# A change to a kernel

A Trainium2 kernel in raw Bass. Each change is traced through the code before it is run; then its result is given, and at the end why.

## The inputs

From the reference program:

~~~python
D_MODEL = 2048
BATCH = 1
SEQ = 256
DEPTH = 2
HEAD_DIM = 128
EPS = 1e-6
DN_QK_HEADS = 8
DN_V_HEADS = 16
DN_DK = 128
DN_DV = 128
DN_CONV = 4
DN_CHUNK = 64
SW_HEADS = 8
SW_PATTERNS = ((128, 1), (512, 4), (2048, 16))
SW_GROUPS = 3
SW_BLOCK = 128
ROPE_THETA = 500000.0
ROPE_DIM = HEAD_DIM // 4
SC_WIDTH = 3072
SC_CONV = 3
A_Q = DN_QK_HEADS * DN_DK
A_K = DN_QK_HEADS * DN_DK
A_V = DN_V_HEADS * DN_DV
A_Z = A_V
B_Q = SW_GROUPS * SW_HEADS * HEAD_DIM
B_K = SW_HEADS * HEAD_DIM
B_V = SW_HEADS * HEAD_DIM
B_Z = B_V
HYB_IN = A_Q + A_K + A_V + A_Z + 2 * DN_V_HEADS + B_Q + B_K + B_V + B_Z
HYB_MIX = A_V + B_V
N_EVEN = (DEPTH + 1) // 2
N_ODD = DEPTH // 2
DEPTH_2 = 1
SSM_WIDTH = D_MODEL // 2
SSM_GROUP = 16
SSM_GROUPS = SSM_WIDTH // SSM_GROUP
SSM_STATE = 64
DT_MIN = 0.001
DT_MAX = 0.1
ATTN_HEADS = 8
ATTN_WIDTH = ATTN_HEADS * HEAD_DIM
MOBA_BLOCK = 256
MOBA_TOPK = 3
Q_BLOCK = 128
REL_BUCKETS = 32
REL_MAX_DIST = 128
D_FF = 4 * D_MODEL
N_MOD = 6
NEG_INF = -1e30
def setup_inputs(seed=0):
    out = dict(first_inputs(seed))
    for name, value in second_inputs(seed + 1).items():
        if name != "x":
            out[name + "_2"] = value
    return out
def setup_inputs(seed=0):
    import zlib
    import numpy as np
    out = dict(_drawn_inputs(seed))
    spreads = {}
    factors = {'rel_bias_2': 3.609,
     'norm_mix_g_2': 8.0,
     'ssm_a_re_2': 64.0,
     'ssm_a_im_2': 64.0,
     'ssm_log_dt_2': 64.0,
     'ssm_b_re_2': 64.0,
     'ssm_b_im_2': 64.0,
     'ssm_c_re_2': 64.0,
     'ssm_c_im_2': 64.0,
     'w_glu_2': 2.712,
     'b_glu_2': 61.92,
     'norm_mlp_g_2': 6.132,
     'norm_final_g_2': 7.811}
    for name, (base, spread) in spreads.items():
        noise = np.random.default_rng([zlib.crc32(name.encode()), seed]).standard_normal(out[name].shape)
        drawn = base * np.exp(spread * noise) if base else spread * noise
        out[name] = __import__('jax').numpy.asarray(drawn.astype(out[name].dtype))
    for name, factor in factors.items():
        out[name] = (out[name] * factor).astype(out[name].dtype)
    return out
~~~

## The kernel

This version passes the check below. Parts that the changes do not touch are left out, as marked.

~~~python
import math
import numpy as np
import concourse.bass as bass
from concourse import mybir
P = 128
T = 256
D = 2048
KC = D // P
EPS = 1e-6
NEG = -1e30
F32 = mybir.dt.float32
F32R = mybir.dt.float32r
# ... lines 13 to 16 left out
V_HEADS = 16
# ... lines 18 to 26 left out
SLAB_N = 4
SLAB = SLAB_K * SLAB_N * P
# ... lines 29 to 34 stand in the diff
N_HYB = QK_HEADS * HYB_GROUPS_PER_HEAD
OUT_A_K, OUT_B_K = 16, 8
# ... lines 37 to 46 left out
CONST_WIDTHS = [
    ("ident", 128), ("upper", 128), ("ones", 128),
# ... lines 49 to 55 stand in the diff
    at, out = 0, {}
    for name, w in widths:
# ... lines 58 to 68 left out
def program(nc, stack, ins, out_d):
    base0 = 16512
    top = [base0]
    named = [0]
    def place(name, shape, dt=F32):
        n = 4
        for s in shape[1:]:
            n *= s
        n = (n + 31) // 32 * 32
        t = nc.alloc_sbuf_tensor_at(name, list(shape), dt, offset=top[0])
        top[0] += n
        assert top[0] <= 229368, (name, top[0])
        return t
# ... lines 82 to 85 left out
    xs = place("xs", [P, KC, 2 * T], F32R)
# ... lines 87 to 94 left out
    rn = place("rn", [P, 8])
    mhalf = place("mhalf", [P, 8])
    dnh = place("dnh", [P, 8])
    hid_at = top[0]
# ... lines 99 to 115 left out
    ident, upper, ones = C("ident"), C("upper"), C("ones")
    top[0] = arena + 16384
# ... lines 118 to 120 left out
    top[0] = arena
    hyc = place("hyc", [P, HYC_N])
    def H(name):
        at, w = HYC[name]
        return hyc[:, at:at + w]
    cb = place("cb", [P, 4, 4 + T])
    qkv = place("qkv", [P, 4, T])
# ... lines 128 to 132 left out
    gB = place("gB", [P, 4, P])
    eg = place("eg", [P, 2, P])
# ... lines 135 to 141 stand in the diff
    Xm = place("Xm", [P, 4, 64])
    vn0 = place("vn0", [P, 2, P])
# ... lines 144 to 147 left out
    gsel = place("gsel", [P, 4])
    gcum = place("gcum", [P, V_HEADS, 2])
    gnat = place("gnat", [P, V_HEADS, 2])
    ngcum = place("ngcum", [P, V_HEADS, 2])
    beta = place("beta", [P, V_HEADS, 2])
    bhalf = place("bhalf", [P, V_HEADS, 2])
    bexp = place("bexp", [P, V_HEADS, 2])
# ... lines 155 to 161 stand in the diff
    vnat = place("vnat", [P, T])
    bzs = place("bzs", [P, T])
    bth = place("bth", [P, T])
    yb = place("yb", [P, T])
# ... lines 166 to 174 stand in the diff
    uu = place("uu", [P, 4, T])
    pc = place("pc", [P, 4, 2 + T])
    yv = place("yv", [P, 4, T])
    sth = place("sth", [P, 4, T])
    sc_end = top[0]
    top[0] = x_at - 4 * (4 * SLAB + 512)
    ada_at = top[0]
# ... lines 182 to 184 left out
    top[0] = arena2
# ... lines 186 to 203 left out
    top[0] = hid_at
# ... lines 205 to 211 left out
    top[0] = hid_at + 24 * 2 * T * 4
# ... lines 213 to 225 left out
    top[0] = second
# ... lines 227 to 229 left out
    top[0] = hid_at + 24 * 2 * T * 4
# ... lines 231 to 240 left out
    top[0] = toep_at
    ATT_BUFS = ((qvs, mSb, mPT, mvn, my, msm), (place("qvs1", [P, 2, T]), place("mSb1", [P, 384]),
                place("mPT1", [P, 384]), place("mvn1", [P, T]), place("my1", [P, T]), place("msm1", [P, 8])))
    top[0] = second
# ... lines 245 to 249 left out
    def sem(name):
        return stack.enter_context(nc.semaphore(name))
    G = [stack.enter_context(nc.psum_tensor(f"gemm{n}", [P, 512], F32)) for n in range(4)]
    ps0, ps1, ps2, ps3 = [stack.enter_context(nc.psum_tensor(f"side{n}", [P, 512], F32)) for n in range(4)]
# ... lines 254 to 265 left out
    norm_sq, norm_sum, norm_var, norm_rn, norm_bc = (sem("norm_" + n) for n in ("sq", "sum", "var", "rn", "bc"))
    norm_y, norm_hi, xs_ready = sem("norm_y"), sem("norm_hi"), sem("xs_ready")
    dve_step, act_step, pool_step = sem("dve_step"), sem("act_step"), sem("pool_step")
    setup = sem("setup")
    Z = {}
    def S(name):
        if name not in Z:
            Z[name] = sem(name)
        return Z[name]
    def wait_lo(eng, q, slot):
        wait(eng, lo_ready[slot], q + 1)
    def walk(q0, nslabs, split, hook=None, slot0=0, pool=POOL_REST, after=None):
        for sl in range(nslabs):
            nxt = sl + AHEAD
            split(q0 + nxt // RING, nxt % RING, pool if after is None or nxt < nslabs else after)
            if hook is not None:
                hook(slot0 + 2 * sl)
                hook(slot0 + 2 * sl + 1)
    Q_OUTA = N_HYB * 2
# ... lines 285 to 301 left out
    G_MRG = G_QKV + 2
    G_WO = G_MRG + 12
# ... lines 304 to 315 stand in the diff
    ADA_2 = {2 * m: m for m in range(8)}
    ADA_3 = {3 * (m // 2) + m % 2: m for m in range(8)}
# ... lines 318 to 326 left out
    def four(ap):
        return ap.unsqueeze(1).to_broadcast([P, 4, ap.shape[1]])
    block = stack.enter_context(nc.Block())
    @block.sync
    def _(sp):
# ... lines 332 to 341 left out
        sp.dma_start(wab_at[:], ins["wab"]).then_inc(loads["hyb"], 16)
# ... lines 343 to 390 left out
    def _(pe):
        mm = nc.tensor.matmul
        def group(g, q0, nslabs, rhs, ready, hook=None, slot0=0):
            for sl in range(nslabs):
# ... lines 395 to 398 left out
                for n in range(SLAB_N):
                    if sl == 0:
                        wait(pe, bank_freed, 4 * g + n - 3)
                    for k in range(SLAB_K):
# ... lines 403 to 406 left out
                        mm(G[n][:, :], wh[:, slot, at:at + P], xk, start=first, stop=False,
                           skip_group_check=True)
                        op = mm(G[n][:, T:2 * T], wl[:, slot, at:at + P], xk[:, 0:T], start=False, stop=last,
                                skip_group_check=True)
# ... lines 411 to 423 left out
        def norm(n):
            wait(pe, norm_sq, SQ_BEFORE[n] + 4)
            for j in range(4):
                for c in range(2):
                    op = mm(ps0[:, c:c + 1], norm_bufs[n][0][:, j, c * P:(c + 1) * P], ones[:, 0:1],
                            start=(j == 0 and c == 0), stop=(j == 3), skip_group_check=True)
# ... lines 430 to 454 stand in the diff
                pe.wait_ge(S("d_sq"), it + 1)
                for a in range(2):
                    for c in range(2):
                        op = mm(ps0[:, 2 * a + c:2 * a + c + 1], sqq[:, a, c * P:(c + 1) * P], ones[:, 0:1],
                                start=True, stop=True)
                op.then_inc(S("p_norm"), 1)
# ... lines 461 to 477 stand in the diff
                pe.wait_ge(S("a_eg"), it + 1)
                for c in range(2):
                    nc.tensor.transpose(ps0[:, c * P:(c + 1) * P], qkv[:, 1, c * P:(c + 1) * P], ident)
                for j in range(4):
                    op = nc.tensor.transpose(ps1[:, j * P:(j + 1) * P],
                                             qkv[:, 2 + j // 2, (j % 2) * P:(j % 2 + 1) * P], ident)
                op.then_inc(S("p_nat"), 1)
            elif s == 4:
                pe.wait_ge(S("d_A"), it + 1)
                for j in range(4):
                    op = nc.tensor.transpose(ps2[:, j * P:(j + 1) * P], gB[:, j, :], ident)
                op.then_inc(S("p_AT"), 1)
            elif s < 23:
                lv, part = (s - 5) // 3 + 1, (s - 5) % 3
                b = 1 << lv
                if part == 0:
# ... lines 494 to 499 stand in the diff
                    op.then_inc(S("p_X"), 1)
                elif part == 1:
# ... lines 502 to 504 left out
                    for j in range(4):
                        op = mm(ps0[:, 256 + j * 64:256 + (j + 1) * 64], Em[:, j, :], Xm[:, j, :], start=True, stop=True)
# ... lines 507 to 539 left out
            elif s == 27:
                pe.wait_ge(S("a_o"), it + 1)
                for j in range(4):
                    op = mm(ps2[:, j:j + 1], sqo[:, j, :], ones[:, 0:1], start=True, stop=True)
                op.then_inc(S("p_osum"), 1)
# ... lines 545 to 576 stand in the diff
                pe.wait_ge(S("b_p"), it + 1)
                for j in range(3):
                    op = nc.tensor.transpose(ps3[:, j * P:(j + 1) * P], Pb[:, j * P:(j + 1) * P], ident)
                op.then_inc(S("bp_pt"), 1)
            elif k == 7:
                pe.wait_ge(S("b_pt"), it + 1)
                mm(ps3[:, 0:T], vnat[:, 0:P], PT[:, 0:T], start=True, stop=False, skip_group_check=True)
                mm(ps3[:, P:T], vnat[:, P:T], PT[:, T:T + P], start=False, stop=True,
                   skip_group_check=True).then_inc(S("bp_o"), 1)
        def heads(it):
            def hook(slot):
                if slot in DELTA_AT:
                    delta(DELTA_AT[slot], it)
                if slot in ATTN_AT:
                    attn(ATTN_AT[slot], it)
            return hook
# ... lines 593 to 595 left out
        for gi in range(3):
            group(gi, 2 * gi, 8, xs_of, xs_wait(0), lambda slot: gates(GATE_PE.get(slot)), 16 * gi)
# ... lines 598 to 606 left out
        for gi in range(3):
# ... lines 608 to 635 left out
        def ssm(j):
            def hook(slot):
# ... lines 638 to 664 left out
        mm(ps0[0:8, :], rel_sb[:, :], L("onehot")[0:32, :], start=True, stop=True).then_inc(S("tp_set"), 1)
# ... lines 666 to 668 left out
        for n in range(4):
            if n >= 1:
                pe.wait_ge(S("t_set"), n + 1)
            mm(ps0[:, :], L("flip"), toep[:, 2 * n:2 * n + 2, :], start=True, stop=True).then_inc(S("tp_set"), 1)
# ... lines 673 to 723 left out
    def _(act):
        A = nc.scalar.activation
        steps = [0]
        def link(op):
            steps[0] += 1
            op.then_inc(act_step, 1)
            act.wait_ge(act_step, steps[0])
# ... lines 731 to 733 left out
        def split(q, slot, _):
# ... lines 735 to 737 left out
            A(wh[:, slot, :], raw[:, slot, :], ACT.Copy).then_inc(hi_ready, 1)
        def evac(g, q_end):
            for n in range(SLAB_N):
# ... lines 741 to 745 left out
                A(tmp[:, n, :], G[n][:, T:2 * T], ACT.Copy).then_inc(tmp_ready, 1)
        def norm(n, m=None):
# ... lines 748 to 753 left out
            for q in range(4):
                act.wait_ge(norm_y, 4 * m + q + 1)
                o = xs[:, 4 * q:4 * q + 4, 0:T]
                if shift_of(n) is None:
                    A(o, y[:, :, :], ACT.Copy).then_inc(norm_hi, 1)
# ... lines 759 to 763 left out
        for slot in range(AHEAD):
            split(0, slot, POOL_ALL)
        norm(0, 0)
# ... lines 767 to 783 stand in the diff
            if slot == 26:
                act.wait_ge(S("d_conv"), h + 1)
                A(th[:, :, :], qkv[:, :, :], ACT.Tanh, scale=0.5).then_inc(S("a_tanh"), 1)
            elif slot == 30:
                act.wait_ge(S("d_silu"), h + 1)
                A(sqq[:, 0:2, :], qkv[:, 0:2, :], ACT.Square).then_inc(S("d_sq"), 1)
        def delta(s, it):
# ... lines 791 to 802 left out
            elif s == 3:
                act.wait_ge(S("p_nat"), it + 1)
                for j in range(4):
                    v, c = j // 2, j % 2
                    A(kb[:, j, :], ps0[:, c * P:(c + 1) * P], ACT.Copy, scale=bexp[:, 2 * it + v, c:c + 1])
                    A(rhsv[:, j, :], ps1[:, j * P:(j + 1) * P], ACT.Copy, scale=bhalf[:, 2 * it + v, c:c + 1])
# ... lines 809 to 814 stand in the diff
                A(Em[:, :, :], ps1[:, :], ACT.Copy).then_inc(S("a_E"), 1)
            elif s == 23:
                act.wait_ge(S("p_v0"), it + 1)
                A(vn0[:, :, :], ps2[:, 0:2 * P], ACT.Copy)
                A(wTn[:, :, :], ps2[:, 2 * P:4 * P], ACT.Copy, scale=-1.0).then_inc(S("a_v0"), 1)
            elif s == 26:
                act.wait_ge(S("p_o"), it + 1)
                A(osb[:, :, :], ps1[:, :], ACT.Copy)
                A(sqo[:, :, :], ps1[:, :], ACT.Square).then_inc(S("a_o"), 1)
            elif s == 28:
                act.wait_ge(S("ya"), it + 1)
                A(hid[:, bass.ds(2 * it, 2), 0:T], yh[:, :, :].rearrange("p j i -> p (j i)"), ACT.Copy
                  ).then_inc(S("ya_hi"), 1)
        def attn(k, it):
# ... lines 829 to 838 stand in the diff
                  accum_out=smx[:, 3:4]).then_inc(S("ba_e"), 1)
            elif k == 6:
                act.wait_ge(S("bp_pt"), it + 1)
                A(PT[:, :], ps3[:, 0:384], ACT.Copy).then_inc(S("b_pt"), 1)
            elif k == 7:
                act.wait_ge(S("yb"), it + 1)
                A(hid[:, 16 + it, 0:T], yb[:, :], ACT.Copy).then_inc(S("yb_hi"), 1)
        def heads(it):
            def hook(slot):
                if slot in DELTA_AT:
                    delta(DELTA_AT[slot], it)
                if slot in ATTN_AT:
                    attn(ATTN_AT[slot], it)
# ... lines 852 to 858 stand in the diff
            conv(slot, 0)
        def both(h):
            before = heads(h - 1)
            def hook(slot):
                before(slot)
                conv(slot, h)
            return hook
        hyb(0, first_head)
# ... lines 867 to 873 stand in the diff
                act.dma_start(x[:], ins["x"]).then_inc(loads["xback"], 16)
            evac(G_OUTA + gi, Q_OUTA + 2 * gi + 2)
        with act.Fori(0, 4) as i:
            walk(Q_OUTB + i, 4, split)
# ... lines 878 to 880 left out
        with act.Fori(0, N_SC_ITER) as j:
# ... lines 882 to 887 left out
            A(hid[:, bass.ds(4 * j, 4), 0:T], yv[:, :, :], ACT.Copy).then_inc(S("sc_hi"), 1)
# ... lines 889 to 906 left out
        def ssm(j):
            def hook(slot):
                if slot == 0:
                    A(bs[:, 0, :], bb1[:, bass.ds(j * P, P)], ACT.Copy)
                    A(bs[:, 1, :], bb2[:, bass.ds(j * P, P)], ACT.Copy).then_inc(S("m_bs"), 1)
# ... lines 912 to 918 left out
        with act.Fori(0, SSM_CHUNKS) as j:
# ... lines 920 to 926 left out
            A(hid2[:, 16 + j, 0:T], uT[:, j, :], ACT.Copy).then_inc(S("m_hi"), 1)
        for i in range(2):
# ... lines 929 to 935 left out
            A(hid2[:, 4 * i:4 * i + 4, 0:T], uT[:, 4 * i:4 * i + 4, :], ACT.Copy).then_inc(S("glu_hi"), 1)
# ... lines 937 to 955 left out
        with act.Fori(0, B_HEADS // 2) as pair:
            for s in range(2):
                h, qv = 2 * pair + s, ATT_BUFS[s][0]
                A(qv[:, 0, :], att[:, 3 * h, :], ACT.Copy, scale=DK_SCALE)
                A(qv[:, 1, :], att[:, 3 * h + 2, :], ACT.Copy).then_inc(S("t_qv"), 1)
# ... lines 961 to 968 left out
            for s in range(2):
                h, pt = 2 * pair + s, ATT_BUFS[s][2]
                act.wait_ge(S("tp_pt"), h + 1)
                A(pt[:, :], ATT_BANKS[s][2][:, 0:384], ACT.Copy).then_inc(S("t_pt"), 1)
            for s in range(2):
                h, yh_ = 2 * pair + s, ATT_BUFS[s][4]
                act.wait_ge(S("t_y"), h + 1)
                A(hid2[:, 8 + h, 0:T], yh_[:, :], ACT.Copy).then_inc(S("t_hi"), 1)
        with act.Fori(0, 4) as i:
# ... lines 978 to 989 left out
            A(hid2[:, bass.ds(16 + 4 * i, 4), 0:T], macc[:, :, :], ACT.Copy).then_inc(S("mrg_hi"), 1)
# ... lines 991 to 994 left out
        with act.Fori(0, FF_QUARTERS) as c:
            with act.Fori(0, 4) as i:
# ... lines 997 to 999 left out
                A(hid2[:, bass.ds(4 * i, 4), 0:T], mt[:, :, :], ACT.Copy).then_inc(S("ff_hi"), 1)
# ... lines 1001 to 1004 left out
    def _(pool):
        def split(q, slot, mine):
# ... lines 1007 to 1011 left out
            nc.gpsimd.tensor_tensor(wl[:, slot, :], raw[:, slot, :], wh[:, slot, :].bitcast(F32),
                                    ALU.subtract).then_inc(lo_ready[slot], 1)
        def norm(n):
            pool.wait_ge(norm_var, n + 1)
            nc.gpsimd.tensor_tensor(rn[:, 0:2], nrm[:, 0:2], mhalf[:, 0:2], ALU.pow).then_inc(norm_rn, 1)
        def heads(it):
# ... lines 1018 to 1024 stand in the diff
                elif s == 27:
                    pool.wait_ge(S("d_onrm"), it + 1)
# ... lines 1027 to 1047 stand in the diff
        norm(1)
        with pool.Fori(0, 48) as i:
            walk(Q_SC + i, 4, split)
        with pool.Fori(0, 12) as i:
            walk(Q_SCOUT + i, 4, split)
# ... lines 1053 to 1056 left out
        def tables(j):
            def hook(slot):
# ... lines 1059 to 1088 left out
    def _(dve):
        tt, ts, stt = nc.vector.tensor_tensor, nc.vector.tensor_scalar, nc.vector.scalar_tensor_tensor
        steps = [0]
        def link(op):
            steps[0] += 1
            op.then_inc(dve_step, 1)
            dve.wait_ge(dve_step, steps[0])
# ... lines 1096 to 1098 left out
        def split(q, slot, pools):
# ... lines 1100 to 1104 left out
            tt(wl[:, slot, :], raw[:, slot, :], wh[:, slot, :].bitcast(F32), ALU.subtract).then_inc(lo_ready[slot], 1)
# ... lines 1106 to 1108 left out
        def added(g):
            dve.wait_ge(bank_freed, 4 * g + 4)
# ... lines 1111 to 1117 left out
        def norm(n, m, w, into=None):
# ... lines 1119 to 1126 left out
            ts(nrm[:, 0:2], ps0[:, 0:2], 1.0 / D, EPS, ALU.mult, ALU.add).then_inc(norm_var, 1)
# ... lines 1128 to 1168 left out
        def hc(t):
            return t[:, :, :].rearrange("p h c -> p c h")
# ... lines 1171 to 1202 stand in the diff
            if slot in TAP_AT:
                tap = TAP_AT[slot]
                if tap == 0:
                    added(3 * h)
# ... lines 1207 to 1217 left out
            elif slot == 28:
                dve.wait_ge(S("a_tanh"), h + 1)
                stt(qkv[:, :, :], th[:, :, :], 1.0, qkv[:, :, :], ALU.add, ALU.mult).then_inc(S("d_silu"), 1)
        def delta(s, it):
            if s == 0:
                dve.wait_ge(S("p_norm"), it + 1)
                ts(nrm[:, 0:4], ps0[:, 0:4], 4 * EPS, None, ALU.add).then_inc(S("d_nrm"), 1)
                dve.wait_ge(S("a_z"), it + 1)
                stt(zs[:, :, :], th[:, 2:4, :], 1.0, zz[:, :, :], ALU.add, ALU.mult)
            elif s == 1:
                dve.wait_ge(S("p_bc"), it + 1)
                stt(qkv[:, 0, :], qkv[:, 0, :], DK_SCALE, ps0[:, 0:T], ALU.mult, ALU.mult)
                tt(qkv[:, 1, :], qkv[:, 1, :], ps0[:, T:2 * T], ALU.mult).then_inc(S("d_qk"), 1)
                pv = ps1[:, :].rearrange("p (j i) -> p j i", j=4)
                tt(gA[:, :, :], pv, four(H("mask_t")), ALU.add)
                tt(gB[:, :, :], pv, four(H("mask_s")), ALU.add).then_inc(S("d_gm"), 1)
            elif s == 2:
                dve.wait_ge(S("p_kk"), it + 1)
# ... lines 1236 to 1254 stand in the diff
                b = 1 << lv
                if part == 0:
                    dve.wait_ge(S("p_X"), 6 * it + lv)
                    mask = H("levels")[:, (lv - 1) * 64:lv * 64]
                    tt(Xm[:, :, :], ps0[:, 0:256].rearrange("p (j i) -> p j i", j=4), four(mask), ALU.mult
                       ).then_inc(S("d_X"), 1)
                elif part == 1:
                    dve.wait_ge(S("p_DX"), 6 * it + lv)
                    left = Dm[:, :, :].rearrange("p j (m two b) -> p j m two b", two=2, b=b)[:, :, :, 0, :]
                    pv = ps0[:, 256:512].rearrange("p (j m b) -> p j m b", j=4, b=b)
                    tt(left, pv, left, ALU.add).then_inc(S("d_D"), 1)
# ... lines 1266 to 1273 left out
            elif s == 27:
                dve.wait_ge(S("p_osum"), it + 1)
                ts(nrm[:, 4:8], ps2[:, 0:4], 1.0 / P, EPS, ALU.mult, ALU.add).then_inc(S("d_onrm"), 1)
            elif s == 28:
                dve.wait_ge(S("p_obc"), it + 1)
                yf = yh[:, :, :].rearrange("p j i -> p (j i)")
                link(stt(yf, osb[:, :, :].rearrange("p j i -> p (j i)"), dnh[:, 0:1], ps2[:, :], ALU.mult, ALU.mult))
                tt(yf, yf, zs[:, :, :].rearrange("p v i -> p (v i)"), ALU.mult).then_inc(S("ya"), 1)
                dve.wait_ge(S("ya_hi"), it + 1)
                yv2 = yh[:, :, :].rearrange("p (v c) i -> p v (c i)", v=2)
# ... lines 1284 to 1317 stand in the diff
                dve.wait_ge(S("b_p2"), 2 * it + 1)
                tt(Pb[:, :], Pb[:, :], Sb[:, 2, :], ALU.add).then_inc(S("b_p2"), 1)
# ... lines 1320 to 1322 left out
            elif k == 7:
                dve.wait_ge(S("bp_o"), it + 1)
                stt(yb[:, :], ps3[:, 0:T], 0.5, bzs[:, :], ALU.mult, ALU.mult).then_inc(S("yb"), 1)
# ... lines 1326 to 1328 left out
        def heads(it):
            def hook(slot):
                if slot in DELTA_AT:
                    delta(DELTA_AT[slot], it)
                if slot in ATTN_AT:
                    attn(ATTN_AT[slot], it)
# ... lines 1335 to 1341 stand in the diff
                           (zz[:, n, :] if n < 2 else bb[:, n - 2, :]) if gi == 1 else bb[:, n + 2, :])
                    add(g, n, out)
        def first_head(slot):
            gates(GATE_DVE.get(slot))
            conv(slot, 0)
        def both(h):
            before = heads(h - 1)
            def hook(slot):
                before(slot)
                conv(slot, h)
            return hook
        hyb(0, first_head)
        dve.wait_ge(loads["hyb"], 32)
        with dve.Fori(1, QK_HEADS) as h:
            restart()
# ... lines 1357 to 1363 stand in the diff
                ts(smx[:, 0:1], smx[:, 0:1], 0.0, None, ALU.mult).then_inc(S("first_done"), 1)
# ... lines 1365 to 1367 left out
        with dve.Fori(0, 4) as i:
            restart()
            walk(Q_OUTB + i, 4, split)
# ... lines 1371 to 1385 left out
        def ada(g, m):
            dve.wait_ge(ada_in[m % ADA_RING], 16 * (2 * g + m // ADA_RING + 1))
            for k in range(2):
# ... lines 1389 to 1393 left out
                else:
                    stt(aacc[:, :], src, w, aacc[:, :], ALU.mult, ALU.add).then_inc(S("ada_used"), 1)
                    dve.wait_ge(S("ada_used"), 8 * g + m + 1)
        def beside(g, at, first=0):
            def hook(slot):
# ... lines 1399 to 1401 left out
        def ada_out(g):
            dve.wait_ge(S("ada_sum"), g + 1)
            tt(mod[:, bass.ds(4 * g, 4)], ps2[:, 0:4], V("b_ada", 4 * g, 4), ALU.add).then_inc(S("ada_mod"), 1)
        with dve.Fori(0, N_SC_ITER) as j:
            restart()
            for gi in range(4):
# ... lines 1408 to 1425 left out
                elif gi == 3:
                    dve.wait_ge(S("sca_t"), j + 1)
                    link(stt(cc[:, :, :], sth[:, :, :], 1.0, cc[:, :, :], ALU.add, ALU.mult))
                    stt(yv[:, :, :], yv[:, :, :], 0.5, cc[:, :, :], ALU.mult, ALU.mult).then_inc(S("sc_y"), 1)
# ... lines 1430 to 1435 left out
        R = [trg[:, r, :] for r in range(8)]
# ... lines 1437 to 1473 left out
        with dve.Fori(0, 4) as i:
# ... lines 1475 to 1479 left out
            tt(x[:, bass.ds(4 * i, 4), :], x[:, bass.ds(4 * i, 4), :], uu[:, :, :], ALU.add).then_inc(x_ready, 1)
# ... lines 1481 to 1550 left out
        def ssm(j):
            def hook(slot):
# ... lines 1553 to 1574 left out
        with dve.Fori(0, SSM_CHUNKS) as j:
# ... lines 1576 to 1581 left out
            stt(yt[:, :], uT[:, j, :], V("ssm_d", j, 1), ps2[:, 0:T], ALU.mult, ALU.add).then_inc(S("m_y"), 1)
# ... lines 1583 to 1605 left out
        tt(bvec[:, :], ps0[0:8, :], L("negrow")[0:8, :], ALU.add).then_inc(S("t_set"), 1)
# ... lines 1607 to 1681 left out
        with dve.Fori(0, FF_QUARTERS) as c:
            restart()
            link(nc.vector.memset(macc[:, :, :], 0.0))
            with dve.Fori(0, 4) as i:
# ... lines 1686 to 1690 left out
                stt(mt[:, :, :], fx[:, :, :], 0.0, fx[:, :, :], ALU.max, ALU.mult).then_inc(S("ff"), 1)
# ... lines 1692 to 1700 left out
def _pad_cols(a, n=P):
    out = np.zeros((n, a.shape[1]), np.float32)
    out[:a.shape[0]] = a
    return out
def constant_tables():
# ... lines 1706 to 1714 left out
    nm0 = -((r // 2 == c // 2) & (r == c + 1)).astype(f)
# ... lines 1716 to 1718 left out
    for window, dil in ((128, 1), (512, 4), (2048, 16)):
        rel = q - k
        ok = (rel >= 0) & (rel % dil == 0) & (rel <= window)
        m = np.where(ok, 0.0, NEG).astype(f)
        blocks += [m[0:P, 0:P], m[P:, 0:P], m[P:, P:]]
    half = 16
# ... lines 1725 to 1739 stand in the diff
    nf = np.maximum(n, 1).astype(f)
    large = 16 + (np.log(nf / f(16)) / f(math.log(128 / 16)) * f(16)).astype(np.int32)
    bucket = np.where(n < 16, n, np.minimum(large, 31))
    onehot = ((np.arange(32)[:, None] == bucket[None, :]) & (rel >= 0)[None, :]).astype(f)
    negrow = np.tile(np.where(rel >= 0, 0.0, NEG).astype(f)[None, :], (8, 1))
    top = (i < 64)
# ... lines 1746 to 1754 left out
        out.append(np.ascontiguousarray(np.concatenate([tabs[name] for name, _ in widths], 1), dtype=f))
# ... lines 1756 to 1763 left out
def lay_out(i):
# ... lines 1765 to 1768 left out
    for h in range(QK_HEADS):
        qkv = [h, 8 + h, 16 + 2 * h, 17 + 2 * h]
# ... lines 1771 to 1837 left out
~~~

## The check

Each version is built for the chip and then run in the instruction-level simulator with its race detector on. The run must end, and the outputs must be finite and agree with the reference within bounds. A version can fail by a data race, a semaphore race, a deadlock, NaN or inf, wrong values, a read of memory that it has not written, or a refusal by the build. The simulator fills memory that was never written with NaN and refuses most reads of bytes that still belong to an earlier tile. The race detector takes semaphore waits and drains, with what follows from them, as order. Queue order serves between TensorE's matmuls and transposes, except in the row-tile case below; on another engine it does not order a compute instruction's write after an earlier compute instruction's read, whatever the distance. It also counts as data races, when nothing orders them, two engines on one PSUM bank and 32-partition quadrant, reads included; two matmuls from different row tiles of one tiling mode into one bank and quadrant; and two Pool instructions in which different Q7 cores both read or both write the same 16 partitions, the cores being counted from each operand's start partition. A wait on an engine's compute instruction covers its earlier compute instructions. Most reads of SBUF or PSUM bytes last written under another tensor's name are refused, padding included.

## Change 1, to the kernel above

~~~diff
--- before.py
+++ after.py
@@ -29,6 +29,7 @@
 RING = 4
 AHEAD = 3
 POOL_ALL = (0, 1, 2, 3)
+POOL_NONE = ()
 POOL_REST = (1, 3)
 KSLABS = KC // SLAB_K
 HYB_GROUPS_PER_HEAD = 3
@@ -49,7 +50,7 @@
 ]
 HYB_CONST_WIDTHS = [
     ("mask_t", 128), ("mask_s", 128), ("nm0", 128), ("nm0t", 128), ("levels", 6 * 64),
-    ("att_mask", 3 * 384), ("cos", 256), ("sin", 256), ("rot", 32),
+    ("att_mask", 3 * 384), ("cos", 256), ("sin", 256), ("sel", 32),
 ]
 LATE_CONST_WIDTHS = [("flip", 128), ("onehot", 512), ("negrow", 512), ("emask", 8), ("sgn", 1), ("nsgn", 1)]
 def offsets(widths):
@@ -135,7 +136,6 @@
     kb = place("kb", [P, 4, P])
     kd = place("kd", [P, 2, P])
     rhsv = place("rhsv", [P, 4, P])
-    wab_off = top[0]
     AT = place("AT", [P, 4, P])
     Dm = place("Dm", [P, 4, P])
     Em = place("Em", [P, 4, P])
@@ -155,7 +155,7 @@
     kdecf = place("kdecf", [P, V_HEADS, 2])
     gt = place("gt", [P, 6, 2 * V_HEADS])
     bb = place("bb", [P, 6, T])
-    rb = place("rb", [32, 2, T])
+    rb = nc.alloc_sbuf_tensor_at("rb", [32, 4, T], F32, offset=top[0])
     Sb = place("Sb", [P, PATTERNS, 384])
     Pb = place("Pb", [P, 384])
     PT = place("PT", [P, 384])
@@ -166,9 +166,10 @@
     smx = place("smx", [P, 8])
     osb, sqo = AT, Dm
     yh = kb
-    wab_at = nc.alloc_sbuf_tensor_at("wab", [P, KC, 32], F32, offset=wab_off)
-    wabh = nc.alloc_sbuf_tensor_at("wabh", [P, KC, 32], F32R, offset=wab_off + 2048)
-    wabl = nc.alloc_sbuf_tensor_at("wabl", [P, KC, 32], F32R, offset=wab_off + 4096)
+    gates_at = hid_at + 8 * 2 * T * 4
+    wab2 = nc.alloc_sbuf_tensor_at("wab2", [P, KC, P], F32R, offset=gates_at)
+    wab_at = nc.alloc_sbuf_tensor_at("wab", [P, KC, 32], F32, offset=gates_at + KC * P * 4)
+    gsum = nc.alloc_sbuf_tensor_at("gsum", [64, 2 * T], F32, offset=gates_at + KC * (P + 32) * 4)
     top[0] = arena
     top[0] = arena
     cc = place("cc", [P, 4, T])
@@ -304,12 +305,13 @@
     G_FF = G_WO + 4
     assert Q_END * 4 == ins["stream"].shape[0] - RING
     DELTA_AT = {1 + int(s * 1.55): s for s in range(29)}
-    ATTN_AT = {**{3 + 4 * k: k for k in range(8)}, 25: 8}
+    ATTN_AT = {3: 0, 6: 1, 11: 2, 16: 3, 21: 4, 26: 5, 31: 6, 36: 7}
+    HALVES = [*range(16, 32), *range(0, 16)]
     outa_chunks = list(range(0, 12)) + list(range(16, 20))
     outb_chunks = list(range(12, 16)) + list(range(20, 24))
     TAP_AT = {17: 0, 19: 1, 21: 2, 23: 3}
-    GATE_PE, GATE_ACT = {33: 0, 39: 1}, {18: 0, 35: 1, 37: 2, 41: 3}
-    GATE_DVE = {20: 0, 34: 1, 36: 2, 38: 3, 40: 4, 42: 5}
+    GATE_PE, GATE_ACT = {24: 0, 31: 1, 39: 2}, {12: 0, 35: 1, 37: 2, 41: 3}
+    GATE_DVE = {14: 0, 27: 1, 34: 2, 36: 3, 38: 4, 40: 5, 42: 6}
     TABLE_AT = {s: g for g, s in enumerate((0, 1, 3, 4, 6, 8, 9, 11))}
     SCAN_AT = {s: g for g, s in enumerate((2, 3, 5, 6, 8, 10, 11, 13))}
     SUM_AT = {5: (0,), 6: (1,), 8: (2,), 10: (3,), 11: (4,), 13: (5,), 15: (6, 7)}
@@ -430,25 +432,29 @@
             op.then_inc(norm_sum, 1)
             wait(pe, norm_rn, n + 1)
             for c in range(2):
-                op = mm(ps1[:, c * P:(c + 1) * P], rn[:, c:c + 1].to_broadcast([P, P]), ident, start=True, stop=True)
+                op = nc.tensor.transpose(ps1[:, c * P:(c + 1) * P], rn[:, c:c + 1].to_broadcast([P, P]), ident)
             op.then_inc(norm_bc, 1)
         def gates(step):
             if step == 0:
+                pe.wait_ge(S("l_half"), 2)
                 pe.wait_ge(S("gate_dve"), 1)
-                for c in range(2):
-                    for k in range(KC):
-                        lh = xs[:, k, c * P:(c + 1) * P]
-                        ll = xs[:, k, T + c * P:T + (c + 1) * P]
-                        o = ps0[:, 32 * c:32 * c + 32]
-                        mm(o, lh, wabh[:, k, :], start=(k == 0), stop=False, skip_group_check=True)
-                        mm(o, lh, wabl[:, k, :], start=False, stop=False, skip_group_check=True)
-                        op = mm(o, ll, wabh[:, k, :], start=False, stop=(k == KC - 1), skip_group_check=True)
+                for k in range(KC):
+                    op = mm(ps0[:, :], wab2[:, k, :], xs[:, k, :], start=(k == 0), stop=(k == KC - 1))
                 op.then_inc(S("gate_pe"), 1)
             elif step == 1:
-                pe.wait_ge(S("gate_dve"), 4)
+                pe.wait_ge(S("gate_dve"), 2)
                 for c in range(2):
-                    mm(ps1[:, 16 * c:16 * c + 16], upper, gnat[:, :, c], start=True, stop=True)
-                    op = mm(ps1[:, 32 + 16 * c:48 + 16 * c], ones, gnat[:, :, c], start=True, stop=True)
+                    o = ps1[:, 32 * c:32 * c + 32]
+                    mm(o, gsum[0:64, c * P:(c + 1) * P], H("sel")[0:64, :], start=True, stop=False,
+                       skip_group_check=True)
+                    op = mm(o, gsum[0:32, T + c * P:T + (c + 1) * P], H("sel")[0:32, :], start=False, stop=True,
+                            skip_group_check=True)
+                op.then_inc(S("gate_pe"), 1)
+            elif step == 2:
+                pe.wait_ge(S("gate_dve"), 5)
+                for c in range(2):
+                    mm(ps0[:, 16 * c:16 * c + 16], upper, gnat[:, :, c], start=True, stop=True)
+                    op = mm(ps0[:, 32 + 16 * c:48 + 16 * c], ones, gnat[:, :, c], start=True, stop=True)
                 op.then_inc(S("gate_pe"), 1)
         def delta(s, it):
             if s == 0:
@@ -461,17 +467,15 @@
             elif s == 1:
                 pe.wait_ge(S("l_rn"), it + 1)
                 for j in range(4):
-                    mm(ps0[:, j * P:(j + 1) * P], rn[:, j:j + 1].to_broadcast([P, P]), ident, start=True, stop=True)
+                    nc.tensor.transpose(ps0[:, j * P:(j + 1) * P], rn[:, j:j + 1].to_broadcast([P, P]), ident)
                 for j in range(4):
-                    op = mm(ps1[:, j * P:(j + 1) * P], gsel[:, j:j + 1].to_broadcast([P, P]), upper,
-                            start=True, stop=True)
+                    op = nc.tensor.transpose(ps1[:, j * P:(j + 1) * P], gsel[:, j:j + 1].to_broadcast([P, P]), ident)
                 op.then_inc(S("p_bc"), 1)
             elif s == 2:
                 pe.wait_ge(S("d_qk"), it + 1)
                 for c in range(2):
-                    kc_ = qkv[:, 1, c * P:(c + 1) * P]
-                    mm(ps2[:, c * P:(c + 1) * P], kc_, kc_, start=True, stop=True)
-                    op = mm(ps2[:, (2 + c) * P:(3 + c) * P], kc_, qkv[:, 0, c * P:(c + 1) * P], start=True, stop=True)
+                    qk_ = ps2[:, :].rearrange("p (a c i) -> p a c i", a=2, c=2)[:, :, c, :]
+                    op = mm(qk_, qkv[:, 1, c * P:(c + 1) * P], qkv[:, 0:2, c * P:(c + 1) * P], start=True, stop=True)
                 op.then_inc(S("p_kk"), 1)
             elif s == 3:
                 pe.wait_ge(S("d_gm"), it + 1)
@@ -494,6 +498,7 @@
                     wait(pe, S("d_D"), 7 * it + lv)
                     if lv == 1:
                         pe.wait_ge(S("a_nat"), it + 1)
+                        pe.wait_ge(S("a_AT"), it + 1)
                     for j in range(4):
                         left = Dm[:, j, :].rearrange("p (m two b) -> p m two b", two=2, b=b)[:, :, 0, :]
                         op = mm(ps0[:, j * 64:(j + 1) * 64], AT[:, j, :], left, start=True, stop=True)
@@ -545,32 +550,26 @@
             elif s == 28:
                 pe.wait_ge(S("l_orn"), it + 1)
                 for j in range(4):
-                    op = mm(ps2[:, j * P:(j + 1) * P], rn[:, 4 + j:5 + j].to_broadcast([P, P]), ident,
-                            start=True, stop=True)
+                    op = nc.tensor.transpose(ps2[:, j * P:(j + 1) * P], rn[:, 4 + j:5 + j].to_broadcast([P, P]), ident)
                 op.then_inc(S("p_obc"), 1)
         def attn(k, it):
-            if k < 2:
+            if k == 1:
                 pe.wait_ge(bank_freed, 12 * it + 12)
-                if k == 1:
-                    pe.wait_ge(S("b_rope"), 2 * it + 1)
-                mm(ps3[0:32, :], H("rot"), bb[:, 2 * k:2 * k + 2, :], start=True, stop=True
-                   ).then_inc(S("bp_rope"), 1)
-            elif k == 2:
-                pe.wait_ge(S("b_rope"), 2 * it + 2)
                 for c in range(2):
                     op = nc.tensor.transpose(ps3[:, c * P:(c + 1) * P], bb[:, 4, c * P:(c + 1) * P], ident)
                 op.then_inc(S("bp_vn"), 1)
-            elif k == 3:
+            elif k == 2:
                 pe.wait_ge(S("b_vn"), it + 1)
+                pe.wait_ge(S("b_rope"), it + 1)
                 for a in range(PATTERNS):
                     op = mm(ps3[:, a * P:(a + 1) * P], bb[:, a, 0:P], bb[:, 3, 0:P], start=True, stop=True)
                 op.then_inc(S("bp_s"), 1)
-            elif k == 4:
+            elif k == 3:
                 pe.wait_ge(S("b_s"), 3 * it + 1)
                 for a in range(2):
                     op = mm(ps3[:, a * T:(a + 1) * T], bb[:, a, P:T], bb[:, 3, :], start=True, stop=True)
                 op.then_inc(S("bp_s"), 1)
-            elif k == 5:
+            elif k == 4:
                 pe.wait_ge(S("b_s"), 3 * it + 2)
                 mm(ps3[:, 0:T], bb[:, 2, P:T], bb[:, 3, :], start=True, stop=True).then_inc(S("bp_s"), 1)
             elif k == 6:
@@ -767,17 +766,17 @@
         def gates(step):
             if step == 0:
                 act.wait_ge(loads["hyb"], 32)
-                A(wabh[:, :, :], wab_at[:, :, :], ACT.Copy).then_inc(S("gate_act"), 1)
+                A(wab2[:, :, 0:32], wab_at[:, :, :], ACT.Copy).then_inc(S("gate_act"), 1)
             elif step == 1:
-                act.wait_ge(S("gate_dve"), 2)
+                act.wait_ge(S("gate_dve"), 3)
                 A(gt[:, 1, :], gt[:, 0, :], ACT.Exp, scale=-1.0).then_inc(S("gate_act"), 1)
                 A(gt[:, 3, :], gt[:, 2, :], ACT.Exp, scale=-1.0).then_inc(S("gate_act"), 1)
                 A(gt[:, 5, :], V("a_log"), ACT.Exp).then_inc(S("gate_act"), 1)
             elif step == 2:
-                act.wait_ge(S("gate_dve"), 3)
+                act.wait_ge(S("gate_dve"), 4)
                 A(gt[:, 3, :], gt[:, 3, :], ACT.Ln).then_inc(S("gate_act"), 1)
             elif step == 3:
-                act.wait_ge(S("gate_dve"), 5)
+                act.wait_ge(S("gate_dve"), 6)
                 A(bexp[:, :, :], gcum[:, :, :], ACT.Exp).then_inc(S("gate_act"), 1)
                 A(kdecf[:, :, :], kdecf[:, :, :], ACT.Exp).then_inc(S("gate_act"), 1)
         def conv(slot, h):
@@ -809,6 +808,9 @@
                 for v in range(2):
                     op = A(kd[:, v, :], ps0[:, 0:P], ACT.Copy, scale=kdecf[:, 2 * it + v, 0:1])
                 op.then_inc(S("a_nat"), 1)
+            elif s == 4:
+                act.wait_ge(S("p_AT"), it + 1)
+                A(AT[:, :, :], ps2[:, :], ACT.Copy).then_inc(S("a_AT"), 1)
             elif 5 <= s < 23 and (s - 5) % 3 == 2:
                 lv = (s - 5) // 3 + 1
                 act.wait_ge(S("p_E"), 6 * it + lv)
@@ -829,10 +831,10 @@
             if k == 0:
                 act.wait_ge(bank_freed, 12 * it + 12)
                 A(bth[:, :], bb[:, 5, :], ACT.Tanh, scale=0.5).then_inc(S("ba_z"), 1)
-            elif k == 2:
+            elif k == 1:
                 act.wait_ge(S("bp_vn"), it + 1)
                 A(vnat[:, :], ps3[:, 0:T], ACT.Copy).then_inc(S("b_vn"), 1)
-            elif k == 5:
+            elif k == 4:
                 act.wait_ge(S("b_mx"), it + 1)
                 A(Sb[:, :, 0:P], Sb[:, :, 0:P], ACT.Exp, bias=smx[:, 0:1], accum_out=smx[:, 2:3])
                 A(Sb[:, :, P:3 * P], Sb[:, :, P:3 * P], ACT.Exp, bias=smx[:, 1:2],
@@ -852,7 +854,7 @@
             return hook
         def hyb(h, hook=None):
             for gi in range(3):
-                walk(6 * h + 2 * gi, 8, split, hook, 16 * gi, POOL_ALL)
+                walk(6 * h + 2 * gi, 8, split, hook, 16 * gi, POOL_NONE)
                 evac(3 * h + gi, 6 * h + 2 * gi + 2)
         def first_head(slot):
             gates(GATE_ACT.get(slot))
@@ -867,7 +869,7 @@
         with act.Fori(1, QK_HEADS) as h:
             hyb(h, both(h))
         for gi in range(4):
-            walk(Q_OUTA + 2 * gi, 8, split, heads(7) if gi < 3 else None, 16 * gi, POOL_ALL,
+            walk(Q_OUTA + 2 * gi, 8, split, heads(7) if gi < 3 else None, 16 * gi, POOL_NONE,
                  None if gi < 3 else POOL_REST)
             if gi == 3:
                 act.wait_ge(S("first_done"), 1)
@@ -1018,7 +1020,7 @@
             def hook(slot):
                 s = DELTA_AT.get(slot)
                 if s == 0:
-                    nc.gpsimd.tensor_copy(gsel[:, :], gcum_g(it))
+                    nc.gpsimd.tensor_copy(gsel[:, :], gcum[:, bass.ds(2 * it, 2), :])
                     pool.wait_ge(S("d_nrm"), it + 1)
                     nc.gpsimd.tensor_tensor(rn[:, 0:4], nrm[:, 0:4], mhalf[:, 0:4], ALU.pow
                                             ).then_inc(S("l_rn"), 1)
@@ -1027,21 +1029,20 @@
                     nc.gpsimd.tensor_tensor(rn[:, 4:8], nrm[:, 4:8], mhalf[:, 4:8], ALU.pow
                                             ).then_inc(S("l_orn"), 1)
             return hook
-        def gcum_g(it):
-            return gnat[:, bass.ds(2 * it, 2), :]
         nc.gpsimd.memset(mhalf[:, :], -0.5).then_inc(S("l_half"), 1)
-        pool.wait_ge(S("l_half"), 1)
+        nc.gpsimd.memset(wab2[:, :, 64:P].bitcast(F32), 0.0).then_inc(S("l_half"), 1)
+        pool.wait_ge(S("l_half"), 2)
         for slot in range(AHEAD):
             split(0, slot, POOL_ALL)
         norm(0)
         for gi in range(3):
-            walk(2 * gi, 8, split, pool=POOL_ALL)
-        pool.wait_ge(S("gate_pe"), 2)
+            walk(2 * gi, 8, split, pool=POOL_NONE)
+        pool.wait_ge(S("gate_dve"), 6)
         with pool.Fori(1, QK_HEADS) as h:
             for gi in range(3):
-                walk(6 * h + 2 * gi, 8, split, heads(h - 1), 16 * gi, POOL_ALL)
+                walk(6 * h + 2 * gi, 8, split, heads(h - 1), 16 * gi, POOL_NONE)
         for gi in range(4):
-            walk(Q_OUTA + 2 * gi, 8, split, heads(7) if gi < 3 else None, 16 * gi, POOL_ALL,
+            walk(Q_OUTA + 2 * gi, 8, split, heads(7) if gi < 3 else None, 16 * gi, POOL_NONE,
                  None if gi < 3 else POOL_REST)
         with pool.Fori(0, 4) as i:
             walk(Q_OUTB + i, 4, split)
@@ -1171,32 +1172,35 @@
         def gates(step):
             if step == 0:
                 dve.wait_ge(S("gate_act"), 1)
-                tt(wabl[:, :, :], wab_at[:, :, :], wabh[:, :, :].bitcast(F32), ALU.subtract
+                tt(wab2[:, :, 32:64], wab_at[:, :, :], wab2[:, :, 0:32].bitcast(F32), ALU.subtract
                    ).then_inc(S("gate_dve"), 1)
             elif step == 1:
                 dve.wait_ge(S("gate_pe"), 1)
-                pv = ps0[:, 0:64].rearrange("p (c a h) -> p c a h", c=2, a=2)
+                nc.vector.tensor_copy(gsum[:, :], ps0[0:64, :]).then_inc(S("gate_dve"), 1)
+            elif step == 2:
+                dve.wait_ge(S("gate_pe"), 2)
+                pv = ps1[:, 0:64].rearrange("p (c a h) -> p c a h", c=2, a=2)
                 link(nc.vector.tensor_copy(ch(0), pv[:, :, 0, :]))
                 link(tt(ch(4), pv[:, :, 1, :], V("dt_bias").rearrange("p (c h) -> p c h", c=2), ALU.add))
                 stt(gt[:, 2, :], gt[:, 4, :], -1.0, gt[:, 4, :], ALU.mult, ALU.max).then_inc(S("gate_dve"), 1)
-            elif step == 2:
+            elif step == 3:
                 dve.wait_ge(S("gate_act"), 4)
                 ts(gt[:, 3, :], gt[:, 3, :], 1.0, None, ALU.add).then_inc(S("gate_dve"), 1)
                 link(ts(gt[:, 1, :], gt[:, 1, :], 1.0, None, ALU.add))
                 link(nc.vector.reciprocal(gt[:, 1, :], gt[:, 1, :]))
                 link(nc.vector.tensor_copy(hc(beta), ch(1)))
                 link(ts(bhalf[:, :, :], beta[:, :, :], 0.5, None, ALU.mult))
-            elif step == 3:
+            elif step == 4:
                 dve.wait_ge(S("gate_act"), 5)
                 link(stt(gt[:, 4, :], gt[:, 4, :], 0.0, gt[:, 3, :], ALU.max, ALU.add))
                 stt(hc(gnat), ch(5), -1.0, ch(4), ALU.mult, ALU.mult).then_inc(S("gate_dve"), 1)
-            elif step == 4:
-                dve.wait_ge(S("gate_pe"), 2)
-                pg = ps1[:, 0:64].rearrange("p (a c h) -> p a c h", a=2, c=2)
+            elif step == 5:
+                dve.wait_ge(S("gate_pe"), 3)
+                pg = ps0[:, 0:64].rearrange("p (a c h) -> p a c h", a=2, c=2)
                 link(nc.vector.tensor_copy(hc(gcum), pg[:, 0]))
                 link(ts(ngcum[:, :, :], gcum[:, :, :], -1.0, None, ALU.mult))
                 tt(hc(kdecf), pg[:, 1], hc(gcum), ALU.subtract).then_inc(S("gate_dve"), 1)
-            elif step == 5:
+            elif step == 6:
                 dve.wait_ge(S("gate_act"), 7)
                 link(tt(bexp[:, :, :], bexp[:, :, :], beta[:, :, :], ALU.mult))
         def conv(slot, h):
@@ -1236,19 +1240,20 @@
                 dve.wait_ge(S("a_dec"), it + 1)
                 for j in range(4):
                     v, c = j // 2, j % 2
-                    stt(gB[:, j, :], ps2[:, c * P:(c + 1) * P], beta[:, 2 * it + v, c:c + 1], gB[:, j, :],
+                    stt(gB[:, j, :], ps2[:, (2 + c) * P:(3 + c) * P], beta[:, 2 * it + v, c:c + 1], gB[:, j, :],
                         ALU.mult, ALU.mult)
                 two = gA[:, :, :].rearrange("p (v c) i -> p v (c i)", v=2)
-                tt(two, ps2[:, 2 * P:4 * P].unsqueeze(1).to_broadcast([P, 2, 2 * P]), two, ALU.mult)
+                tt(two, ps2[:, 0:2 * P].unsqueeze(1).to_broadcast([P, 2, 2 * P]), two, ALU.mult)
                 tt(qe[:, :, :], qkv[:, 0, P:T].unsqueeze(1).to_broadcast([P, 2, P]), eg[:, :, :], ALU.mult
                    ).then_inc(S("d_A"), 1)
+            elif s == 3:
+                dve.wait_ge(S("d_A"), it + 1)
+                link(tt(Dm[:, :, :], gB[:, :, :], four(H("nm0")), ALU.mult))
+                tt(Dm[:, :, :], Dm[:, :, :], four(ident), ALU.add)
             elif s == 4:
                 dve.wait_ge(S("p_AT"), it + 1)
                 pv = ps2[:, :].rearrange("p (j i) -> p j i", j=4)
-                nc.vector.tensor_copy(AT[:, :, :], pv)
-                tt(Dm[:, :, :], gB[:, :, :], four(H("nm0")), ALU.mult)
                 link(tt(Em[:, :, :], pv, four(H("nm0t")), ALU.mult))
-                tt(Dm[:, :, :], Dm[:, :, :], four(ident), ALU.add)
                 tt(Em[:, :, :], Em[:, :, :], four(ident), ALU.add).then_inc(S("d_D"), 1)
             elif 5 <= s < 23:
                 lv, part = (s - 5) // 3 + 1, (s - 5) % 3
@@ -1284,34 +1289,33 @@
                 low(hid[:, bass.ds(2 * it, 2), T:2 * T], yv2, hid[:, bass.ds(2 * it, 2), 0:T]
                     ).then_inc(S("ya_lo"), 1)
         def attn(k, it):
-            if k < 2:
-                dve.wait_ge(S("bp_rope"), 2 * it + k + 1)
-                two = bb[0:32, 2 * k:2 * k + 2, :]
-                cosb, sinb = (H(n)[0:32, :].unsqueeze(1).to_broadcast([32, 2, T]) for n in ("cos", "sin"))
-                tt(rb[:, :, :], ps3[0:32, :].rearrange("p (a i) -> p a i", a=2), sinb, ALU.mult)
-                tt(two, two, cosb, ALU.mult).then_inc(S("b_cos"), 1)
-                dve.wait_ge(S("b_cos"), 2 * it + k + 1)
-                tt(two, two, rb[:, :, :], ALU.add).then_inc(S("b_rope"), 1)
-                if k == 0:
-                    dve.wait_ge(S("ba_z"), it + 1)
-                    stt(bzs[:, :], bth[:, :], 1.0, bb[:, 5, :], ALU.add, ALU.mult)
-            elif k in (3, 4, 5):
-                dve.wait_ge(S("bp_s"), 3 * it + k - 2)
+            if k == 0:
+                added(3 * it + 2)
+                qk = bb[0:32, 0:4, :]
+                cosb, sinb = (H(n)[0:32, :].unsqueeze(1).to_broadcast([32, 4, T]) for n in ("cos", "sin"))
+                dve.wait_ge(S("ba_z"), it + 1)
+                link(stt(bzs[:, :], bth[:, :], 1.0, bb[:, 5, :], ALU.add, ALU.mult))
+                link(nc.vector.stream_shuffle(rb[:, :, :], qk, HALVES))
+                tt(qk, qk, cosb, ALU.mult)
+                link(tt(rb[:, :, :], rb[:, :, :], sinb, ALU.mult))
+                tt(qk, qk, rb[:, :, :], ALU.add).then_inc(S("b_rope"), 1)
+            elif k in (2, 3, 4):
+                dve.wait_ge(S("bp_s"), 3 * it + k - 1)
                 m = H("att_mask").rearrange("p (a i) -> p a i", a=3)
-                if k == 3:
+                if k == 2:
                     sel, pv = (slice(0, 3), slice(0, P)), ps3[:, 0:384].rearrange("p (a i) -> p a i", a=3)
-                elif k == 4:
+                elif k == 3:
                     sel, pv = (slice(0, 2), slice(P, 3 * P)), ps3[:, :].rearrange("p (a i) -> p a i", a=2)
                 else:
                     sel, pv = (slice(2, 3), slice(P, 3 * P)), ps3[:, 0:T].unsqueeze(1)
                 stt(Sb[:, sel[0], sel[1]], pv, DK_SCALE, m[:, sel[0], sel[1]], ALU.mult, ALU.add
                     ).then_inc(S("b_s"), 1)
-                if k == 5:
+                if k == 4:
                     dve.wait_ge(S("b_s"), 3 * it + 3)
                     nc.vector.tensor_reduce(smx[:, 0:1], Sb[:, :, 0:P], AX.XY, ALU.max, negate=True)
                     nc.vector.tensor_reduce(smx[:, 1:2], Sb[:, :, P:3 * P], AX.XY, ALU.max, negate=True
                                             ).then_inc(S("b_mx"), 1)
-            elif k == 8:
+            elif k == 5:
                 dve.wait_ge(S("ba_e"), it + 1)
                 nc.vector.reciprocal(smx[:, 4:6], smx[:, 2:4])
                 tt(Pb[:, :], Sb[:, 0, :], Sb[:, 1, :], ALU.add).then_inc(S("b_p2"), 1)
@@ -1335,7 +1339,7 @@
             return hook
         def hyb(h, hook=None):
             for gi in range(3):
-                walk(6 * h + 2 * gi, 8, split, hook, 16 * gi, POOL_ALL)
+                walk(6 * h + 2 * gi, 8, split, hook, 16 * gi, POOL_NONE)
                 g = 3 * h + gi
                 for n in range(4):
                     out = (cb[:, n, 4:4 + T] if gi == 0 else
@@ -1357,7 +1361,7 @@
             hyb(h, both(h))
         restart()
         for gi in range(4):
-            walk(Q_OUTA + 2 * gi, 8, split, heads(7) if gi < 3 else None, 16 * gi, POOL_ALL,
+            walk(Q_OUTA + 2 * gi, 8, split, heads(7) if gi < 3 else None, 16 * gi, POOL_NONE,
                  None if gi < 3 else POOL_REST)
             if gi == 3:
                 dve.wait_ge(S("ya_lo"), 8)
@@ -1725,15 +1729,12 @@
     inv = np.power(f(500000.0), -np.arange(half, dtype=f) * f(2.0) / f(32))
     ang = (np.arange(T, dtype=f)[:, None] * inv[None, :]).astype(f)
     cos, sin = np.cos(ang).astype(f).T, np.sin(ang).astype(f).T
-    rot = np.zeros((32, 32), f)
-    for d in range(half):
-        rot[d + half, d] = -1.0
-        rot[d, d + half] = 1.0
+    sel = (np.arange(64)[:, None] % 32 == np.arange(32)[None, :]).astype(f)
     hyc = {
         "mask_t": np.where(c >= r, 0.0, NEG).astype(f), "mask_s": np.where(c < r, 0.0, -NEG).astype(f),
         "nm0": nm0, "nm0t": nm0.T, "levels": np.concatenate(levels, 1),
         "att_mask": np.concatenate(blocks, 1), "cos": _pad_cols(np.concatenate([cos, cos])),
-        "sin": _pad_cols(np.concatenate([sin, sin])), "rot": _pad_cols(rot),
+        "sin": _pad_cols(np.concatenate([-sin, sin])), "sel": _pad_cols(sel),
     }
     rel = 255 - np.arange(512)
     n = np.maximum(rel, 0)
~~~

### Trace

1. Hunks, in order.
- `POOL_NONE = ()`; the constant `rot` becomes `sel`.
- `wab_off` goes. `wab2` (8192 B), `wab` (2048 B) and `gsum` (2048 B) sit at `hid_at + 16384`.
- `rb` becomes [32,4,T], laid over `Sb`.
- `ATTN_AT`, `HALVES` and the `GATE_*` slots change.
- PE: broadcasts become transposes. Gates take three steps on ps0, ps1, ps0. Delta s=1 broadcasts gcum, s=2 merges kk/kq in ps2, and level 1 waits for `a_AT`. Attention k moves.
- ACT: `wab2` high part, renumbered waits, new s==4 copy of ps2 to AT, `POOL_NONE`.
- Pool: gsel from gcum, memset of the `wab2` tail, `l_half` to 2, wait on `gate_dve` 6.
- DVE: seven gate steps, swapped halves of ps2, new s==3, s==4 without the AT copy, rope by `stream_shuffle`.
- Tables: `sel`, signed sin.

2. Gates, counted.
- ACT slot 12 makes gate_act 1; DVE 14 makes gate_dve 1; PE 24 needs l_half 2 and gate_dve 1, making gate_pe 1; DVE 27 makes gate_dve 2; PE 31 makes gate_pe 2.
- DVE 34 makes gate_dve 3; ACT 35 makes gate_act 4; DVE 36 makes gate_dve 4; ACT 37 makes gate_act 5; DVE 38 makes gate_dve 5; PE 39 makes gate_pe 3; DVE 40 makes gate_dve 6; ACT 41 makes gate_act 7; DVE 42 needs 7.
- Each wait names an earlier slot, and no engine needs a slab past its partner's block. There is no cycle.

3. Is every column of `wab2` written before PE reads it? 0:32 is ACT's, 32:64 DVE's and 64:128 Pool's, zeroed through a bitcast to F32. PE waits for `l_half` 2 and for `gate_dve` 1, which itself follows `gate_act` 1. The bytes are covered. Whether the builder accepts a float32r matmul operand zeroed through an F32 view is something the Trainium skill does not say; a small risk remains.

4. Gate arithmetic. The matmul gives [128,512] in one bank. Rows 0:32 are Wh·x, rows 32:64 are Wl·x, and columns T:2T of rows 0:32 are Wh·xlo. `sel[0:64]` sums the first two and `sel[0:32]` adds the third. Both matmuls start at partition 0 and share column group and output, so neither is another row tile of one mode. The start for c=1 clears bits only after c=0 has finished its accumulation. The values are right.

5. Is ps0 overwritten while DVE step 5 still reads it? PE delta s=0 in h=1 waits for `d_sq` 1, which ACT raised back at slot 30, before DVE slot 40. That alone orders nothing. However, PE group 3 at sl 0 first executes `wait(pe, bank_freed, 4 * g + n - 3)`, which is 9 for n=0. That count comes from the group 2 evacuation, which DVE's `add` follows up after slot 42. The line that increments it is left out, but `add(g, n, out)` is on DVE, so step 5 appears covered.

6. Where is the gate scratch? It spans hid chunks 8 to 13. The printed writers `hid[:, bass.ds(2 * it, 2), ...]` reach chunk 8 at it=4, and `hid[:, 16 + it]` starts at 16. Both rewrite under the name hid, long after the gates. Lines 99 to 115, which may hold other tenants, are left out.

7. Delta s=1 and s=2.
- Transposing gsel broadcast gives out[i,c] = gcum[c], what `upper` produced from gnat. Pool's gsel copy follows gate_dve 6.
- With rhs `qkv[:, 0:2, ...]`, a=0 is K·q at ps2 columns 0:2P and a=1 is K·K at 2P:4P. DVE reads (2+c)P for gB and 0:2P for gA, so the swap agrees.

8. Delta s=3 on DVE. It waits for `d_A`, writes Dm from gB, links, and adds ident. Dm is also sqo, whose last PE read in the previous head is behind `p_osum`, which DVE waited for at s=27. The later `d_D` increment is a DVE instruction behind these, so PE's level 1 wait covers Dm.

9. Delta s=4, slot 7. PE writes all four transposes to ps2 and increments `p_AT`. Two engines now react:
- ACT: `act.wait_ge(S("p_AT"), it + 1)` then `A(AT[:, :, :], ps2[:, :], ACT.Copy).then_inc(S("a_AT"), 1)`.
- DVE: `dve.wait_ge(S("p_AT"), it + 1)` then `link(tt(Em[:, :, :], pv, four(H("nm0t")), ALU.mult))` with pv a view of ps2.

Does something put one before the other? DVE never waits for `a_AT`; the only printed waiter is PE at lv 1. ACT's s=4 waits for nothing of DVE's later than what led to `p_AT`, and `d_D` is incremented after the Em read, with PE its printed waiter. Both reads are therefore released by the same increment, on one bank and all four quadrants. Before, DVE read ps2 alone, for the AT copy and then for Em. The Trainium skill's PSUM page says ScalarE reading together with VectorE reading the same bank and quadrant raises the collision, and the check counts reads too. This is met at it=0 and on every head.

10. Could left-out lines order it? Each branch is printed from its wait to its read, with nothing in between. An order would need an ACT wait on a DVE instruction after Em, or the reverse, and neither stands in the hunks. The race stays.

11. Rope. `HALVES` takes rows 16:32 then 0:16, and sin carries -sin in its first half, giving x·cos - x'·sin and x·cos + x'·sin. Links follow the shuffle and the rb product; the last tt is behind both. rb lies over Sb: Sb's first write (k=2) waits for `bp_s`, which is behind `b_rope`. The three score steps rewrite all of Sb before the max. The next rb write comes after `bp_o` of the previous head. It closes.

12. Attention ordering: PE k=1 overwrites ps3 and ACT alone reads it; then `b_vn` and `b_rope` release k=2; `b_s` 3it+1 and 3it+2 release k=3 and k=4. Slot 21 (k=4) is ahead of the group 1 evacuation that refills bb.

13. Splits. With `POOL_NONE` DVE increments `lo_ready` for each slot, while Pool made the first three. The waits are per slot and each refill follows PE's use; the bodies are left out.

14. Weighing: the gates, arithmetic, rope and counts hold. Smaller doubts are the float32r memset and hid's unseen neighbours. The certain fault is the unordered ACT and DVE read of ps2 at delta s=4. The forecast is a data race on a PSUM bank, reported in the first head's delta step.

Verdict before the run: it fails with a data race (chance of passing: 5 in 100).

### Result

The version failed with a data race.

~~~text
PsumBankConflict: PSUM bank conflict (core 0): Activation READ(side2) and the earlier DVE READ(side2) both use PSUM bank 6, partitions 0-31, and nothing orders them: the earlier instruction is DVE instruction #125 and engine Activation is only synchronized with DVE instructions through #121.
Prior Instruction I-9721 : DVE TensorTensor wait:S[p_AT]>=R[DVE_DVE___fori_9611_i_snap_9614] out=[dt.float32@Em_84_set:[[512, 128], [1, 512]]] in=[dt.float32@side2_set:[[512, 128], [1, 512]], dt.float32@hyc_70_set+384:[[2592, 128], [0, 4], [1, 128]]] op=AluOpType.mult  update:S[dve_step]++1
Current Instruction I-6777 : ACT Activation wait:S[p_AT]>=R[Activation_Activation___fori_6648_i_snap_6651] out=[dt.float32@AT_82_set:[[512, 128], [1, 512]]] in=[dt.float32@side2_set:[[512, 128], [1, 512]], 0, 1, 0] func=ActivationFunctionType.Copy  update:S[a_AT]++1
~~~

## Trying a fix

Step 9 found this. The message's earlier read, DVE #125, is the `Em` product over `side2`, alias `ps2`; the current one is ACT's `AT` copy. Both wait only on `p_AT`, and ACT is synchronized with DVE only through #121. Making DVE wait for `a_AT` puts its read second.

~~~diff
--- before.py
+++ after.py
@@ -1252,5 +1252,5 @@
                 tt(Dm[:, :, :], Dm[:, :, :], four(ident), ALU.add)
             elif s == 4:
-                dve.wait_ge(S("p_AT"), it + 1)
+                dve.wait_ge(S("a_AT"), it + 1)
                 pv = ps2[:, :].rearrange("p (j i) -> p j i", j=4)
                 link(tt(Em[:, :, :], pv, four(H("nm0t")), ALU.mult))
~~~

ACT raises `a_AT` once per head, on its only read of `ps2` at this step, and only after `p_AT`. DVE's read therefore follows both the transposes and ACT's copy. ACT's slot 7 needs only `d_A`, which DVE raised at s=2, so no cycle appears in the printed lines, and `d_D` counts stay. The main risk is a later fault that this early stop hid, in the head loop or the attention, where left-out lines matter. Chance of passing: 73 in 100.

The patched version passed the check.

The run confirms that `a_AT` gives the order the detector asked for, and that no second fault showed in the simulator; the patched version was not run on a chip. This cures the fault: the two reads of `ps2` now follow one another. It gives up only their overlap, which the bank does not allow. PE's own wait for `a_AT` at level 1 is now covered by `d_D`, so it could go.

## Why change 1 failed

The deciding rule is that two engines on one PSUM bank and 32-partition quadrant conflict even when both only read. The check states it, and so does the Trainium skill's PSUM page. Before the change DVE alone read `ps2` here, for both the `AT` copy and `Em`.

A chip can be harmed where the two reads overlap in time: that page measured ScalarE-read with VectorE-read raising `PSUM_COLLISION`, with mostly wrong data for the readers.

The trace in hindsight. The trace's forecast was right. Step 9 decided it, naming both instructions, the shared increment and the bank; step 10 added that the printed branches hold nothing between wait and read.

Step 5 rested on the left-out increment of `bank_freed`, step 6 on lines 99 to 115, and step 13 on the left-out split bodies. The patched version keeps all three places, so the check accepts them. It also keeps the float32r bytes zeroed through an F32 view, which closes the doubt in step 3 for the build and the simulator.

To carry over. When a PSUM evacuation is moved to another engine, list every remaining access to that bank: two engines on one bank and 32-partition quadrant with nothing to order them conflict even if both only read. One must then wait for the other; reading the SBUF copy instead also needs a wait for that copy.
